# A change to a kernel

A Trainium2 kernel in Tile for eight cores. Each change is traced through the code before it is run; then its result is given, and at the end why.

## The inputs

From the reference program:

~~~python
D_MODEL = 1024
BATCH = 1
SEQ = 512
DEPTH = 1
GRID_W = 64
CTX_LEN = 256
HEAD_DIM = 64
NA_WIDTH = D_MODEL // 2
NA_HEADS = NA_WIDTH // HEAD_DIM
NA_ROWS = 8
NA_COLS = 16
CONV_CH = D_MODEL // 4
CONV_K = 3
FOURIER_WIDTH = D_MODEL - NA_WIDTH - CONV_CH
FOURIER_GROUPS = 4
FOURIER_GROUP_DIM = FOURIER_WIDTH // FOURIER_GROUPS
IN_WIDTH = 3 * NA_WIDTH + 3 * CONV_CH + FOURIER_WIDTH
N_EXPERTS = 16
CAPACITY_FACTOR = 2
EXPERT_HIDDEN = 256 * (-(-8 * D_MODEL // (3 * 256)))
N_MOD = 6
RMS_EPS = 1e-6
NEG_INF = -1e30
kernel_name = 'hybrid_na_conv_fourier_ec_block'
_drawn_inputs = setup_float32
def setup_float32(seed: int = 0) -> dict:
    key = jax.random.key(0)
    ks = jax.random.split(key, 20)
    d = D_MODEL
    nrm = lambda k, shape, s: jax.random.normal(k, shape, jnp.float32) * s
    return {
        'x': nrm(ks[0], (BATCH, SEQ, d), 1.0),
        'c': nrm(ks[1], (BATCH, d), 1.0),
        'ctx': nrm(ks[2], (BATCH, CTX_LEN, d), 1.0),
        'c_ctx': nrm(ks[3], (d,), 1.0),
        'w_mod': nrm(ks[4], (DEPTH, d, N_MOD * d), 0.5 * d ** -0.5),
        'b_mod': nrm(ks[5], (DEPTH, N_MOD * d), 0.02),
        'g_pre_mix': 1.0 + nrm(ks[6], (DEPTH, d), 0.05),
        'g_post_mix': 1.0 + nrm(ks[7], (DEPTH, d), 0.05),
        'g_pre_ffn': 1.0 + nrm(ks[8], (DEPTH, d), 0.05),
        'g_post_ffn': 1.0 + nrm(ks[9], (DEPTH, d), 0.05),
        'w_in': nrm(ks[10], (DEPTH, d, IN_WIDTH), d ** -0.5),
        'rpb': nrm(ks[11], (DEPTH, NA_HEADS, 2 * NA_ROWS - 1, 2 * NA_COLS - 1), 0.1),
        'conv_w': nrm(ks[12], (DEPTH, CONV_K, CONV_CH), CONV_K ** -0.5),
        'g_mix_out': 1.0 + nrm(ks[13], (DEPTH, d), 0.05),
        'w_out': nrm(ks[14], (DEPTH, d, d), d ** -0.5),
        'w_router': nrm(ks[15], (DEPTH, d, N_EXPERTS), d ** -0.5),
        'w_gate': nrm(ks[16], (DEPTH, N_EXPERTS, d, EXPERT_HIDDEN), d ** -0.5),
        'w_up': nrm(ks[17], (DEPTH, N_EXPERTS, d, EXPERT_HIDDEN), d ** -0.5),
        'w_down': nrm(ks[18], (DEPTH, N_EXPERTS, EXPERT_HIDDEN, d), EXPERT_HIDDEN ** -0.5),
    }
def setup_float32(seed=0):
    import zlib
    import numpy as np
    out = dict(_drawn_inputs(seed))
    spreads = {}
    factors = {'g_post_ffn': 3.803, 'rpb': 2.994}
    for name, (base, spread) in spreads.items():
        noise = np.random.default_rng([zlib.crc32(name.encode()), seed]).standard_normal(out[name].shape)
        drawn = base * np.exp(spread * noise) if base else spread * noise
        out[name] = jnp.asarray(drawn.astype(out[name].dtype))
    for name, factor in factors.items():
        out[name] = (out[name] * factor).astype(out[name].dtype)
    return out
def setup_inputs():
    return {k: jnp.asarray(v).astype(jnp.bfloat16) for k, v in setup_float32(0).items()}
~~~

## The kernel

This version passes the check below.

~~~python
import numpy as np
import concourse.bass as bass
from concourse import mybir
BF = mybir.dt.bfloat16
F32 = mybir.dt.float32
ALU = mybir.AluOpType
ACTF = mybir.ActivationFunctionType
AX = mybir.AxisListType
EPS = 1e-6
TINY = 1e-37
def input_shard_spec():
    a = ("core_a", "core_b", "hbm")
    return {
        "w_mod": (None, None, a),
        "w_gate": (None, a, None, None),
        "w_up": (None, a, None, None),
        "w_down": (None, a, None, None),
        "rpb": (None, a, None, None),
        "conv_w": (None, None, a),
    }
def _constants():
    p = np.arange(128)
    t2, ul, ur = np.meshgrid(np.arange(4), np.arange(16), np.arange(8), indexing="ij")
    t = (4 * (ur * 16 + ul) + t2).reshape(-1)
    ang = 2 * np.pi * ((p[:, None] * t[None, :]) % 512) / 512
    cf = np.concatenate([np.cos(ang), -np.sin(ang)], axis=1).astype(np.float32)
    c = np.arange(64)
    a2 = 2 * np.pi * ((c[:, None] * c[None, :]) % 64) / 64
    s = 1.0 / np.sqrt(32768.0)
    dft = np.stack(
        [np.concatenate([np.cos(a2)[:, h * 32:(h + 1) * 32], np.sin(a2)[:, h * 32:(h + 1) * 32]], axis=1) * s for h in range(2)]
    ).astype(np.float32)
    cl = p // 8
    j = np.arange(32)
    ckr = j - 8
    mask = np.zeros((128, 3, 32, 8), np.float32)
    for v, c0 in enumerate((0, 16, 48)):
        cq = c0 + cl
        cs = np.clip(cq - 8, 0, 48)
        ck = c0 + ckr
        ok = (ck[None, :] >= cs[:, None]) & (ck[None, :] < cs[:, None] + 16) & (ck[None, :] >= 0) & (ck[None, :] < 64)
        mask[:, v] = np.where(ok, 0.0, -1e30)[:, :, None]
    r = p % 8
    ohr = np.zeros((15, 8, 128), np.float32)
    for rk in range(8):
        ohr[rk - r + 7, rk, p] = 1.0
    return cf, dft, mask.reshape(128, 768), ohr.reshape(15, 1024)
def kernel(tc, ins, outs):
    import ml_dtypes
    nc = tc.nc
    V, A, T, G, SP = nc.vector, nc.scalar, nc.tensor, nc.gpsimd, nc.sync
    cf, dft, mask, ohr = _constants()
    cf_d = nc.inline_tensor(cf, name="cf_const")
    dft_d = nc.inline_tensor(dft, name="dft_const")
    mask_d = nc.inline_tensor(mask.astype(ml_dtypes.bfloat16), name="mask_const")
    ohr_d = nc.inline_tensor(ohr.astype(ml_dtypes.bfloat16), name="ohr_const")
    pid = nc.partition_id()
    groups = [list(range(8))]
    def bc(ap, shape):
        return ap.to_broadcast(shape)
    from contextlib import ExitStack
    es = ExitStack()
    with es:
        ARENA = 54 * 1024
        NS = 37
        TOP = 15
        RING = es.enter_context(tc.sbuf_pool(name="ring", bufs=1))
        AR = es.enter_context(tc.sbuf_pool(name="arena", bufs=1))
        PS = es.enter_context(tc.psum_pool(name="ps", bufs=1))
        placed = {False: [], True: []}
        def al(name, shape, dt, a, b, top=False):
            size = int(np.prod(shape[1:])) * (4 if dt == F32 else 2)
            size = -(-size // 32) * 32
            off = 0
            for o, s in sorted((o, s) for o, s, pa, pb in placed[top] if not (pb < a or b < pa)):
                if o - off >= size:
                    break
                off = max(off, o + s)
            assert off + size <= (TOP * 4096 if top else ARENA), (name, off + size)
            placed[top].append((off, size, a, b))
            if top:
                return RING.tile(list(shape), dt, name=name, tag=name, offset=NS * 4096 - off - size)
            return AR.tile(list(shape), dt, name=name, tag=name, offset=off)
        def ps(shape=(128, 512), dt=F32, acc=False):
            return PS.tile(list(shape), dt, name="ps", tag="acc" if acc else "ps", bufs=1 if acc else 7)
        END = 99
        bar = tc.no_sync_barrier
        def warm(n, src):
            p_ = ps()
            for _ in range(n):
                T.matmul(p_[:], idb[:], src, start=True, stop=True)
            bar()
        idf = al("idf", [128, 128], F32, 0, END)
        idb = al("idb", [128, 128], BF, 0, END)
        ones = al("ones", [128, 128], F32, 0, END)
        gmat = al("gmat", [128, 128], F32, 0, 6)
        epsc = al("epsc", [128, 1], F32, 0, END)
        dmy = al("dmy", [128, 1], F32, 0, END)
        io64 = al("io64", [64, 64], F32, 0, END)
        vec = al("vec", [128, 104], F32, 0, 6)
        vecc = al("vecc", [128, 16], F32, 0, 6)
        modall = al("modall", [128, 8, 12], F32, 0, 6)
        YR = al("YR", [128, 8, 64], F32, 0, 5.2)
        G1 = al("G1", [128, 8], F32, 0, END)
        A2 = al("A2", [128, 8], F32, 0, END)
        SH2 = al("SH2", [128, 8], F32, 0, END)
        G2 = al("G2", [128, 8], F32, 0, END)
        x1 = al("x1", [128, 8, 64], F32, 0, END)
        GA = al("GA", [128, 8], F32, 0, 6)
        two = al("two", [128, 1], F32, 0, 6)
        wrf = al("wrf", [128, 8, 16], F32, 0, 6)
        vst0 = al("vst0", [16, 128], BF, 0, 0, top=True)
        vstA = al("vstA", [56, 128], BF, 0, 0, top=True)
        vstB = al("vstB", [35, 128], BF, 0, 3)
        wmod = al("wmod", [128, 8, 768], BF, 0, 0, top=True)
        rpbs = al("rpbs", [15, 31], BF, 0, 0, top=True)
        ohrs = al("ohrs", [15, 8, 128], BF, 0, 0, top=True)
        dsel = al("dsel", [128, 16 * 136], BF, 0, 3.4, top=True)
        msk = al("msk", [128, 3, 256], BF, 0, 3.4, top=True)
        xr = al("xr", [128, 6, 1024], BF, 0, 2, top=True)
        w = al("w", [128, 8, 352], BF, 0, 2, top=True)
        cfs = al("cfs", [128, 1024], F32, 0, 4)
        dfts = al("dfts", [64, 64], F32, 0, 4)
        wrb = al("wrb", [128, 8, 16], BF, 0, 4)
        V.memset(vstB[:], 0.0)
        rows = lambda src: src.rearrange("(t p) -> t p", p=128)
        wmv = ins["w_mod"][0].rearrange("(t p) f -> p t f", p=128)
        G.memset(idf[:], 0.0)
        G.affine_select(out=idf[:], in_=idf[:], compare_op=ALU.not_equal, fill=1.0, base=0, pattern=[[-1, 128]], channel_multiplier=1)
        bar()
        first_exchange = ExitStack()
        cc = first_exchange.enter_context(tc.collective(replica_groups=groups, shared_outs=[modall[:], YR[:]], sems=2))
        A.dma_start(out=vst0[0:8, :], in_=rows(ins["c"][0]))
        A.dma_start(out=vst0[8:16, :], in_=rows(ins["c_ctx"]))
        bar()
        A.dma_start(out=wmod[:, 0:4], in_=wmv[:, 0:4])
        A.dma_start(out=wmod[:, 4:8], in_=wmv[:, 4:8])
        bar()
        A.dma_start(out=xr[:, 0:4, :], in_=ins["x"][0].rearrange("(i p) d -> p i d", p=128))
        SP.dma_start(out=rpbs[:], in_=ins["rpb"][0, 0])
        SP.dma_start(out=ohrs[:], in_=ohr_d[:, :].rearrange("d (k p) -> d k p", k=8))
        SP.dma_start(out=vstA[0:48, :], in_=rows(ins["b_mod"][0]))
        SP.dma_start(out=vstA[48:56, :], in_=rows(ins["g_pre_mix"][0]))
        win = ins["w_in"][0].rearrange("(t p) f -> p t f", p=128)
        for g in range(2):
            SP.dma_start(out=w[:, :, 64 * g:64 * g + 64], in_=win[:, :, bass.ds(pid * 64 + 512 * g, 64)])
        for i, nm in enumerate(("g_post_mix", "g_pre_ffn", "g_post_ffn")):
            G.dma_start(out=vstB[8 * i:8 * i + 8, :], in_=rows(ins[nm][0]))
        gm = ins["g_mix_out"][0]
        G.dma_start(out=vstB[24:32, 0:64], in_=gm[0:512].rearrange("(r p) -> r p", p=64))
        G.dma_start(out=vstB[24:32, 64:96], in_=gm[512:768].rearrange("(r p) -> r p", p=32))
        G.dma_start(out=vstB[24:32, 96:128], in_=gm[768:1024].rearrange("(r p) -> r p", p=32))
        G.dma_start(out=vstB[32:35, 0:32], in_=ins["conv_w"][0])
        V.memset(epsc[:], EPS)
        A.activation(dmy[:], epsc[:], ACTF.Exp)
        V.tensor_copy(idb[:], idf[:])
        V.memset(ones[:], 1.0 / 1024)
        V.memset(two[:], 2.0 / 1024)
        V.memset(gmat[:], 0.0)
        V.memset(gmat[0:64, 0:64], 1.0 / 512)
        V.memset(gmat[64:96, 64:96], 1.0 / 256)
        V.memset(gmat[96:128, 96:128], 1.0 / 256)
        V.memset(dsel[:], 0.0)
        G.tensor_copy(dsel[:].rearrange("p (c x) -> p c x", x=136)[:, :, 0:8], idb[:].rearrange("p (c i) -> p c i", i=8))
        G.iota(io64[:], pattern=[[1, 64]], base=0, channel_multiplier=0, allow_small_or_imprecise_dtypes=True)
        natrow = al("natrow", [128, 512], F32, 0, 5.3)
        natc = al("natc", [128, 8], F32, 0, 5.3)
        G.iota(natrow[:].rearrange("p (c r) -> p c r", r=8), pattern=[[1, 64], [64, 8]], base=0, channel_multiplier=0, allow_small_or_imprecise_dtypes=True)
        G.iota(natc[:], pattern=[[8, 8]], base=0, channel_multiplier=0, allow_small_or_imprecise_dtypes=True)
        eT = al("eT", [128, 8, 48], BF, 0, 3.4, top=True)
        V.memset(eT[:], 0.0)
        bar()
        pvt = ps((128, 16), BF)
        T.transpose(pvt[:], vst0[:], idb[0:16, 0:16])
        V.tensor_copy(vecc[:], pvt[:])
        ex = al("ex", [128, 16], F32, 0, 0)
        A.activation(ex[:], vecc[:], ACTF.Exp, scale=-1.0)
        V.tensor_scalar(ex[:], ex[:], 1.0, None, ALU.add)
        V.reciprocal(ex[:], ex[:])
        sil = al("sil", [128, 16], F32, 0, 0)
        V.tensor_tensor(sil[:], vecc[:], ex[:], ALU.mult)
        s4 = al("s4", [128, 8, 4], BF, 0, 0)
        sv = sil[:].rearrange("p (c t) -> p t c", c=2)
        V.tensor_copy(s4[:, :, 0:2], sv)
        V.tensor_tensor(s4[:, :, 2:4], sv, s4[:, :, 0:2], ALU.subtract)
        A.activation(dmy[:], ex[:, 0:1], ACTF.Sqrt, scale=0.0, bias=epsc[:])
        bar()
        pm = ps((128, 6, 4))
        for k in range(8):
            for b in range(6):
                T.matmul(
                    pm[:, b, :], wmod[:, k, b * 128:(b + 1) * 128], s4[:, k, :],
                    start=(k == 0 and b == 0), stop=(k == 7 and b == 5))
        pms = al("pms", [128, 6, 4], F32, 0, 0)
        V.tensor_copy(pms[:], pm[:])
        modl = al("modl", [128, 6, 2], F32, 0, 1)
        V.tensor_tensor(modl[:], pms[:, :, 0:2], pms[:, :, 2:4], ALU.add)
        bar()
        inc = cc.remote_dma_broadcast_einops(
            modall[:], modl[:].rearrange("p b c -> p (b c)"), remote_sem=cc.sems[0], repeat="R p f -> S p R f")
        flag = al("flag", [1, 8], F32, 0, END)
        modi = G.memset(flag[:], 0.0)
        bar()
        Y = al("Y", [128, 512], F32, 3, 5)
        first = SP.dma_start(out=w[:, :, 128:192], in_=win[:, :, bass.ds(pid * 64 + 1024, 64)])
        SP.dma_start(out=w[:, :, 192:256], in_=win[:, :, bass.ds((pid // 2) * 64 + 2304, 64)])
        for g in range(3):
            SP.dma_start(out=w[:, :, 256 + 32 * g:288 + 32 * g], in_=win[:, :, bass.ds(pid * 32 + 1536 + 256 * g, 32)])
        tc.add_manual_dep(
            first.ins, modi.ins.name,
            mybir.DependencyInfo(mybir.DependencyClass.Sync, mybir.DependencyReason.DATA),
            reason="the exchange of the modulation goes first",
        )
        SP.dma_start(out=xr[:, 4:6, :], in_=ins["ctx"][0].rearrange("(i p) d -> p i d", p=128))
        SP.dma_start(out=msk[:], in_=mask_d[:, :].rearrange("p (v f) -> p v f", v=3))
        SP.dma_start(out=dfts[:], in_=dft_d[bass.ds(pid % 2, 1), :, :].rearrange("a p f -> (a p) f"))
        SP.dma_start(out=wrb[:], in_=ins["w_router"][0].rearrange("(t p) e -> p t e", p=128))
        cfd = SP.dma_start(out=cfs[:], in_=cf_d[:, :])
        stream = [cfd]
        def wdma(out, in_):
            d = SP.dma_start(out=out, in_=in_)
            if len(stream) >= 3:
                tc.add_manual_dep(
                    d.ins, stream[-3].ins.name,
                    mybir.DependencyInfo(mybir.DependencyClass.Sync, mybir.DependencyReason.DATA),
                    reason="bounded depth of the weight stream",
                )
            stream.append(d)
        nslot = [0]
        def slot(shape, n=1):
            i = nslot[0]
            nslot[0] += n
            return RING.tile(shape, BF, name=f"wt{i}", tag=f"wt{i}", offset=(i % NS) * 4096)
        wov = ins["w_out"][0]
        wo = slot([128, 8, 1024], 4)
        SP.dma_start(out=wo[0:64], in_=wov[0:512].rearrange("(r p) d -> p r d", p=64))
        wdma(wo[64:96], wov[512:768].rearrange("(r p) d -> p r d", p=32))
        wdma(wo[96:128], wov[768:1024].rearrange("(r p) d -> p r d", p=32))
        NC = 11
        gt, ut, dt_, db = {}, {}, {}, {}
        jobs = []
        def load(store, key, shape, part, view):
            def job():
                t = slot(shape)
                wdma(t[:] if part is None else t[:, :part, :], view)
                store[key] = t
            jobs.append(job)
        def pump(upto):
            while jobs and nslot[0] < upto:
                jobs.pop(0)()
        def stream_expert(e):
            gv = ins["w_gate"][0, e].rearrange("(t p) f -> p t f", p=128)
            uv = ins["w_up"][0, e].rearrange("(t p) f -> p t f", p=128)
            dv = ins["w_down"][0, e].rearrange("(t p) d -> p t d", p=128)
            for ci in range(NC):
                j = 256 * ci
                for store, view in ((gt, gv), (ut, uv)):
                    load(store, (e, ci), [128, 8, 256], None, view[:, :, j:j + 256])
                if e == 0:
                    load(dt_, ci, [128, 2, 1024], None, dv[:, 2 * ci:2 * ci + 2, :])
            if e == 1:
                for cb in range(4):
                    for f0 in range(0, 22, 8):
                        f1 = min(22, f0 + 8)
                        load(db, (cb, f0 // 8), [128, 8, 256], f1 - f0, dv[:, f0:f1, cb * 256:cb * 256 + 256])
        stream_expert(0)
        stream_expert(1)
        pump(NS - TOP)
        with first_exchange:
            cc.wait_inc(cc.sems[0], inc, acquire=[modall[:]])
            pe_ = ps((128, 8, 31))
            for rk in range(8):
                T.matmul(pe_[:, rk, :], ohrs[:, rk, :], rpbs[:], start=True, stop=True)
            V.tensor_copy(eT[:, :, 8:39], pe_[:])
            pbb = ps((128, 32, 8), acc=True)
            def shift(cl):
                s = 15 - cl
                T.matmul(
                    pbb[:], dsel[:, cl * 128:cl * 128 + 128], eT[:, :, s:s + 32].rearrange("p r j -> p j r"),
                    start=(cl == 0), stop=(cl == 15))
            for cl in range(10):
                shift(cl)
            BB = al("BB", [128, 3, 256], BF, 0, 4)
            pvt = ps((128, 56), BF)
            T.transpose(pvt[:], vstA[:], idb[0:56, 0:56])
            V.tensor_copy(vec[:, 0:56], pvt[:])
            bmod, gpre = vec[:, 0:48], vec[:, 48:56]
            bar()
            xT = al("xT", [128, 8, 512], BF, 1, 3.4, top=True)
            cT = al("cT", [128, 8, 256], BF, 1, 3.1, top=True)
            junk = al("junk", [128, 1024], BF, 1, 2, top=True)
            for k in range(8):
                pt = ps((128, 512), BF)
                for i in range(4):
                    T.transpose(pt[:, i * 128:(i + 1) * 128], xr[:, i, k * 128:(k + 1) * 128], idb[:])
                (A.copy if k % 2 else V.tensor_copy)(xT[:, k, :].rearrange("p (c r) -> p r c", r=8), pt[:].rearrange("p (r c) -> p r c", r=8))
            bar()
            mod = al("mod", [128, 48, 2], F32, 1, 4)
            V.tensor_tensor(
                mod[:], modall[:].rearrange("p r (b c) -> p (r b) c", c=2),
                bc(bmod.unsqueeze(2), [128, 48, 2]), ALU.add)
            a1 = al("a1", [128, 2, 8], F32, 1, 2, top=True)
            for c in range(2):
                V.scalar_tensor_tensor(a1[:, c, :], mod[:, 8:16, c], 1.0, gpre, ALU.add, ALU.mult)
            bar()
            wh = al("wh", [128, 8, 352], BF, 1, 3.4, top=True)
            wl = al("wl", [128, 8, 352], BF, 1, 3.4, top=True)
            wch = al("wch", [128, 8, 128], BF, 1, 3.1, top=True)
            wcl = al("wcl", [128, 8, 128], BF, 1, 3.1, top=True)
            for c0, c1 in ((0, 192), (192, 352)):
                for k in range(8):
                    A.activation(wh[:, k, c0:c1], w[:, k, c0:c1], ACTF.Copy, scale=a1[:, 0, k:k + 1])
                    V.scalar_tensor_tensor(
                        wl[:, k, c0:c1], w[:, k, c0:c1], a1[:, 0, k:k + 1], wh[:, k, c0:c1], ALU.mult, ALU.subtract)
                    if c0 == 0:
                        G.tensor_scalar(wch[:, k, :], w[:, k, 64:192], a1[:, 1, k:k + 1], None, ALU.mult)
                bar()
            for k in range(0, 8, 2):
                pt = ps((128, 2, 256), BF)
                for kk in range(2):
                    for i in range(2):
                        T.transpose(pt[:, kk, i * 128:(i + 1) * 128], xr[:, 4 + i, (k + kk) * 128:(k + kk + 1) * 128], idb[:])
                V.tensor_copy(cT[:, k:k + 2, :], pt[:])
            bar()
            ss = al("ss", [128, 6], F32, 1, 2, top=True)
            rs = al("rs", [128, 6], F32, 1, 2, top=True)
            R = al("R", [128, 768], F32, 1, 3.4, top=True)
            junk2 = al("junk2", [128, 1024], BF, 1, 2, top=True)
            for i in range(5):
                A.activation(junk[:], xr[:, i, :], ACTF.Square, accum_out=ss[:, i:i + 1])
            for k in range(8):
                V.scalar_tensor_tensor(wcl[:, k, :], w[:, k, 64:192], a1[:, 1, k:k + 1], wch[:, k, :], ALU.mult, ALU.subtract)
            for i in range(5, 6):
                V.scalar_tensor_tensor(junk2[:], xr[:, i, :], 1.0, xr[:, i, :], ALU.mult, ALU.mult, accum_out=ss[:, i:i + 1])
            bar()
            shl = al("shl", [128, 8, 2, 2], BF, 1, 2, top=True)
            V.tensor_copy(shl[:, :, :, 0], mod[:, 0:8, :])
            V.tensor_tensor(shl[:, :, :, 1], mod[:, 0:8, :], shl[:, :, :, 0], ALU.subtract)
            A.activation(rs[:], ss[:], ACTF.Sqrt, bias=epsc[:], scale=1.0 / 1024)
            bar()
            A.activation(dmy[:], ss[:, 0:1], ACTF.Exp, scale=0.0)
            bar()
            cols = ((0, 128, 0), (128, 256, 0), (256, 352, 0), (64, 192, 1))
            pg = {}
            def project(gi):
                c0, c1, which = cols[gi]
                n = c1 - c0
                pp = ps((128, 256 if which else 512))
                hi, lo, src = (wch, wcl, cT) if which else (wh, wl, xT)
                o0 = 0 if which else c0
                for k in range(8):
                    T.matmul(pp[0:n, :], hi[:, k, o0:o0 + n], src[:, k, :], start=(k == 0), stop=False)
                    T.matmul(pp[0:n, :], lo[:, k, o0:o0 + n], src[:, k, :], start=False, stop=(k == 7))
                pg[gi] = pp
                bar()
            tA = al("tA", [128, 512], F32, 3, 3.1, top=True)
            tD = al("tD", [128, 256], F32, 3.1, 3.2, top=True)
            tB = al("tB", [128, 512], F32, 3.2, 3.3, top=True)
            tC = al("tC", [96, 512], F32, 3.4, 4, top=True)
            qT = al("qT", [64, 512], F32, 3, 4, top=True)
            kT = al("kT", [64, 640], F32, 3, 4, top=True)
            kcT = al("kcT", [64, 256], F32, 3, 4)
            vT = al("vT", [64, 640], F32, 3, 4, top=True)
            vcT = al("vcT", [64, 256], F32, 3, 4)
            fT = al("fT", [64, 512], F32, 3, 4, top=True)
            project(0)
            project(1)
            project(3)
            for t in (kT, vT):
                G.memset(t[:, 0:64], 0.0)
                G.memset(t[:, 576:640], 0.0)
            for cl in range(10, 16):
                shift(cl)
            bar()
            rsi = al("rsi", [128, 6], F32, 1, 3, top=True)
            V.reciprocal(rsi[:], rs[:])
            pr = ps()
            for i in range(4):
                T.matmul(pr[:, i * 128:(i + 1) * 128], bc(rsi[:, i:i + 1], [128, 128]), idf[:], start=True, stop=True)
            A.copy(R[:, 0:512].rearrange("p (c r) -> p r c", r=8), pr[:].rearrange("p (r c) -> p r c", r=8))
            pr2 = ps((128, 256))
            for i in range(2):
                T.matmul(pr2[:, i * 128:(i + 1) * 128], bc(rsi[:, 4 + i:5 + i], [128, 128]), idf[:], start=True, stop=True)
            A.copy(R[:, 512:768], pr2[:])
            bar()
            pb = ps((128, 4, 2))
            bias = al("bias", [128, 4], F32, 2, 4)
            for gi, (c0, c1, which) in enumerate(cols):
                for k in range(8):
                    T.matmul(pb[0:c1 - c0, gi, :], w[:, k, c0:c1], shl[:, k, which, :], start=(k == 0), stop=(k == 7))
            for gi, (c0, c1, which) in enumerate(cols):
                n = c1 - c0
                V.tensor_reduce(bias[0:n, gi:gi + 1], pb[0:n, gi, :], AX.X, ALU.add)
            bar()
            project(2)
            V.tensor_tensor(tA[:], pg[0][:], R[:, 0:512], ALU.mult)
            A.activation(kT[:, 64:576], tA[64:128, :], ACTF.Identity, bias=bias[64:128, 0:1])
            V.tensor_scalar(qT[:], tA[0:64, :], bias[0:64, 0:1], 0.125, ALU.add, ALU.mult)
            V.tensor_tensor(tD[:], pg[3][:], R[:, 512:768], ALU.mult)
            V.tensor_scalar(kcT[:], tD[0:64, :], bias[0:64, 3:4], None, ALU.add)
            A.activation(vcT[:], tD[64:128, :], ACTF.Identity, bias=bias[64:128, 3:4])
            V.tensor_tensor(tB[:], pg[1][:], R[:, 0:512], ALU.mult)
            V.tensor_scalar(vT[:, 64:576], tB[0:64, :], bias[0:64, 1:2], None, ALU.add)
            A.activation(
                fT[:].rearrange("p (r c) -> p c r", r=8), tB[64:128, :].rearrange("p (c r) -> p c r", r=8),
                ACTF.Identity, bias=bias[64:128, 1:2])
            bar()
            V.tensor_tensor(
                BB[:], bc(pbb[:].rearrange("p j r -> p (j r)").unsqueeze(1), [128, 3, 256]), msk[:], ALU.add)
            V.tensor_tensor(tC[:], pg[2][0:96, :], R[0:96, 0:512], ALU.mult)
            xm = al("xm", [128, 8, 64], BF, 3, END)
            G.tensor_copy(xm[:], xT[:, :, bass.ds(pid * 64, 64)])
            G.tensor_copy(wrf[:], wrb[:])
            pvt = ps((128, 35), BF)
            T.transpose(pvt[:], vstB[:], idb[0:35, 0:35])
            V.tensor_copy(vec[:, 56:91], pvt[:])
            gpost, gpf, gpo = (vec[:, 56 + 8 * i:64 + 8 * i] for i in range(3))
            gmx = vec[:, 80:88]
            cw = vec[0:32, 88:91]
            bar()
            pS = []
            def score(b):
                p_ = ps()
                T.matmul(p_[:, 0:256], qT[:, b * 128:(b + 1) * 128], kT[:, b * 128:b * 128 + 256], start=True, stop=False)
                T.matmul(p_[:, 0:256], idb[:], BB[:, (0, 1, 1, 2)[b], :], start=False, stop=True)
                T.matmul(p_[:, 256:512], qT[:, b * 128:(b + 1) * 128], kcT[:], start=True, stop=True)
                pS.append(p_)
                bar()
            score(0)
            score(1)
            pv = ps((128, 7, 64))
            for jx in range(5):
                T.transpose(pv[:, jx, :], vT[:, jx * 128:(jx + 1) * 128], idf[0:64, 0:64])
            for jx in range(2):
                T.transpose(pv[:, 5 + jx, :], vcT[:, jx * 128:(jx + 1) * 128], idf[0:64, 0:64])
            bar()
            score(2)
            score(3)
            pd = ps((128, 4, 64))
            for a in range(4):
                T.matmul(pd[:, a, :], fT[:, a * 128:(a + 1) * 128], dfts[:], start=True, stop=True)
            bar()
            bgS = al("bgS", [32, 512], F32, 3.6, 4, top=True)
            cgS = al("cgS", [32, 512], F32, 3.6, 4, top=True)
            uS = al("uS", [32, 512], F32, 3.6, 4, top=True)
            zp = al("zp", [32, 514], F32, 3.6, 4, top=True)
            A.activation(cgS[:], tC[32:64, :], ACTF.Identity, bias=bias[32:64, 2:3])
            A.activation(uS[:], tC[64:96, :], ACTF.Identity, bias=bias[64:96, 2:3])
            G.memset(zp[:, 0:1], 0.0)
            G.memset(zp[:, 513:514], 0.0)
            G.tensor_tensor(
                zp[:, 1:513].rearrange("p (r c) -> p c r", r=8), cgS[:].rearrange("p (c r) -> p c r", r=8),
                uS[:].rearrange("p (c r) -> p c r", r=8), ALU.mult)
            G.tensor_scalar(bgS[:], tC[0:32, :], bias[0:32, 2:3], None, ALU.add)
            vk = al("vk", [128, 7, 64], F32, 3.4, 4)
            sS, mx, sm = [], [], []
            for b in range(4):
                mx.append(al(f"mx{b}", [128, 1], F32, 3, 4))
                sm.append(al(f"sm{b}", [128, 1], F32, 3, 4))
                sS.append(al(f"sS{b}", [128, 512], F32, 3.3, 4, top=True))
            def top(b):
                V.tensor_reduce(mx[b][:], pS[b][:], AX.X, ALU.max, negate=True)
                A.activation(sS[b][:], pS[b][:], ACTF.Exp, bias=mx[b][:], accum_out=sm[b][:])
                bar()
            def norm(b):
                V.reciprocal(sm[b][:], sm[b][:])
                V.tensor_scalar(sS[b][:], sS[b][:], sm[b][:], None, ALU.mult)
                bar()
            pna = ps((64, 512), acc=True)
            sTs = [al(f"sT{b}", [128, 512], F32, 4, 4, top=True) for b in range(4)]
            pTs = {}
            def attend(b):
                pT = pTs[b] = ps()
                for c in range(4):
                    T.transpose(pT[:, c * 128:(c + 1) * 128], sS[b][:, c * 128:(c + 1) * 128], idf[:])
                bar()
            def evac(b):
                (V.tensor_copy if b == 0 else A.copy)(sTs[b][:], pTs[b][:])
                bar()
            def values(b):
                for c, vi in enumerate((b, b + 1, 5, 6)):
                    T.matmul(pna[:, b * 128:(b + 1) * 128], vk[:, vi, :], sTs[b][:, c * 128:(c + 1) * 128], start=(c == 0), stop=(c == 3))
                bar()
            top(0)
            top(1)
            norm(0)
            V.tensor_copy(vk[:], pv[:])
            attend(0)
            top(2)
            norm(1)
            evac(0)
            attend(1)
            top(3)
            norm(2)
            evac(1)
            values(0)
            attend(2)
            norm(3)
            evac(2)
            values(1)
            attend(3)
            evac(3)
            values(2)
            ds_ = al("ds", [128, 4, 64], F32, 4, 4, top=True)
            V.tensor_copy(ds_[:], pd[:])
            ef = al("ef", [128, 2, 64], F32, 4, 4, top=True)
            gh = al("gh", [128, 2, 64], F32, 4, 4, top=True)
            V.tensor_tensor(ef[:], ds_[:, 0:2, :], ds_[:, 2:4, :], ALU.add)
            V.tensor_tensor(gh[:], ds_[:, 0:2, :], ds_[:, 2:4, :], ALU.subtract)
            ab = al("ab", [128, 4, 64], F32, 4, 4, top=True)
            V.tensor_tensor(ab[:, 0, :], ef[:, 0, :], ef[:, 1, :], ALU.add)
            V.tensor_tensor(ab[:, 2, :], ef[:, 0, :], ef[:, 1, :], ALU.subtract)
            V.tensor_tensor(ab[:, 1, 0:32], gh[:, 0, 0:32], gh[:, 1, 32:64], ALU.subtract)
            V.tensor_tensor(ab[:, 1, 32:64], gh[:, 0, 32:64], gh[:, 1, 0:32], ALU.add)
            V.tensor_tensor(ab[:, 3, 0:32], gh[:, 0, 0:32], gh[:, 1, 32:64], ALU.add)
            V.tensor_tensor(ab[:, 3, 32:64], gh[:, 0, 32:64], gh[:, 1, 0:32], ALU.subtract)
            pf = ps((32, 4, 128))
            for t2 in range(4):
                T.matmul(pf[:, t2, :], ab[:, t2, 0:32], cfs[:, t2 * 128:(t2 + 1) * 128], start=True, stop=False)
                T.matmul(pf[:, t2, :], ab[:, t2, 32:64], cfs[:, 512 + t2 * 128:512 + (t2 + 1) * 128], start=False, stop=True)
            bar()
            zc = al("zc", [32, 512], F32, 3.6, 4, top=True)
            V.tensor_scalar(zc[:], zp[:, 0:512], cw[:, 0:1], None, ALU.mult)
            V.scalar_tensor_tensor(zc[:], zp[:, 1:513], cw[:, 1:2], zc[:], ALU.mult, ALU.add)
            V.scalar_tensor_tensor(zc[:], zp[:, 2:514], cw[:, 2:3], zc[:], ALU.mult, ALU.add)
            V.tensor_tensor(
                Y[64:96, :].rearrange("p (c r) -> p c r", r=8), bgS[:].rearrange("p (c r) -> p c r", r=8),
                zc[:].rearrange("p (r c) -> p c r", r=8), ALU.mult)
            A.copy(
                Y[96:128, :].rearrange("p (l t r) -> p t l r", t=4, r=8),
                pf[:].rearrange("p t (l r) -> p t l r", r=8))
            values(3)
            V.tensor_copy(Y[0:64, :], pna[:])
            A.activation(dmy[:], sTs[3][:, 0:1], ACTF.Sqrt, scale=0.0, bias=epsc[:])
            bar()
            pump(NS)
            inc = cc.remote_dma_broadcast_einops(YR[:], Y[:], remote_sem=cc.sems[1], rearrange="R p (S t) -> S p R t")
            cc.wait_inc(cc.sems[1], inc, acquire=[YR[:]])
        HG = al("HG", [64, 8, 1024], BF, 5, 6)
        AF = al("AF", [64, 8, 2], F32, 5, 7)
        with tc.collective(replica_groups=groups, shared_outs=[AF[:], HG[:]], sems=2) as cc:
            def ot(v):
                return bc(v.unsqueeze(1), [128, 8, 64])
            def od(v):
                return bc(v.unsqueeze(2), [128, 8, 64])
            V.tensor_tensor(G1[:], mod[:, 16:24, 0], gpost, ALU.mult)
            V.scalar_tensor_tensor(A2[:], mod[:, 32:40, 0], 1.0, gpf, ALU.add, ALU.mult)
            V.tensor_tensor(GA[:], G1[:], A2[:], ALU.mult)
            V.tensor_copy(SH2[:], mod[:, 24:32, 0])
            V.tensor_tensor(G2[:], mod[:, 40:48, 0], gpo, ALU.mult)
            xA = al("xA", [128, 8, 64], F32, 5, 5.3)
            xsq = al("xsq", [128, 8, 64], F32, 5, 5.1)
            V.tensor_tensor(xA[:], xm[:], od(A2[:]), ALU.mult)
            A.activation(xsq[:], xm[:], ACTF.Square)
            pc = ps((64, 16))
            for d in range(8):
                T.matmul(pc[:], bc(SH2[:, d:d + 1], [128, 64]), wrf[:, d, :], start=(d == 0), stop=(d == 7))
            shr = al("shr", [64, 16], F32, 5, 6)
            A.copy(shr[:], pc[:])
            px_ = ps((64, 16))
            for d in range(8):
                T.matmul(px_[:], xA[:, d, :], wrf[:, d, :], start=(d == 0), stop=(d == 7))
            xr_ = al("xAwr", [64, 16], F32, 5, 6)
            A.copy(xr_[:], px_[:])
            def colsum(src, col):
                p_ = ps((64, 1))
                for d in range(8):
                    T.matmul(p_[:], src[:, d, :], col, start=(d == 0), stop=(d == 7))
                return p_
            p_ = colsum(xsq, ones[:, 0:1])
            sxx = al("sxx", [64, 1], F32, 5, 6)
            A.copy(sxx[:], p_[:])
            xAT = al("xAT", [64, 1024], F32, 5, 6)
            natd = al("natd", [128, 1], F32, 4, 5)
            pt64 = ps((64, 1))
            T.matmul(pt64[:], natrow[0:1, 0:64], ones[0:1, 0:1], start=True, stop=True)
            for hh in range(2):
                A.activation(natd[hh * 64:hh * 64 + 64, 0:1], pt64[:], ACTF.Copy, scale=1024.0)
            V.tensor_scalar(natc[:], natc[:], natd[:, 0:1], None, ALU.add)
            bar()
            warm(4, wo[:, 0, 0:512])
            sq = al("sq", [128, 8, 64], F32, 5.15, 5.45)
            sr = al("sr", [128, 64], F32, 5.15, 5.2)
            rgr = al("rgr", [128, 64], F32, 5.15, 5.3)
            yn = al("yn", [128, 8, 64], F32, 5.15, 5.3)
            yhl = al("yhl", [128, 2, 8, 64], BF, 5.15, 5.3)
            A.activation(sq[:], YR[:], ACTF.Square)
            V.tensor_tensor(yn[:], YR[:], od(gmx), ALU.mult)
            V.tensor_reduce(sr[:], sq[:].rearrange("p r t -> p t r"), AX.X, ALU.add)
            pq = ps((128, 64))
            T.matmul(pq[:], gmat[:], sr[:], start=True, stop=True)
            A.activation(rgr[:], pq[:], ACTF.Sqrt, bias=epsc[:])
            V.reciprocal(rgr[:], rgr[:])
            bar()
            pxt = []
            for q in range(2):
                p_ = ps((64, 512))
                for dd in range(4):
                    T.transpose(p_[:, dd * 128:(dd + 1) * 128], xA[:, 4 * q + dd, :], idf[:])
                pxt.append(p_)
            warm(3, wo[:, 0, 0:512])
            V.tensor_tensor(yn[:], yn[:], ot(rgr[:]), ALU.mult)
            A.copy(yhl[:, 0], yn[:])
            V.tensor_tensor(yhl[:, 1], yn[:], yhl[:, 0], ALU.subtract)
            bar()
            mt = al("mt", [128, 8, 512], BF, 5.2, 6)
            for r in range(8):
                V.tensor_scalar(mt[:, r, :], natrow[:], natc[:, r:r + 1], -TINY, ALU.is_lt, ALU.mult)
            for q in range(2):
                A.copy(xAT[:, q * 512:q * 512 + 512], pxt[q][:])
            po = ps((128, 8, 64), acc=True)
            for h in range(2):
                for d in range(8):
                    for r in range(8):
                        T.matmul(
                            po[:, d, :], wo[:, r, d * 128:(d + 1) * 128], yhl[:, h, r, :],
                            start=(r == 0 and h == 0 and d == 0), stop=(r == 7 and h == 1 and d == 7))
            bar()
            pump(NS + 4)
            uA = al("uA", [128, 8, 64], F32, 5.4, 5.5)
            ux = al("ux", [128, 8, 64], F32, 5.4, 5.5)
            usq = al("usq", [128, 8, 64], F32, 5.4, 5.5)
            A.activation(sq[:], po[:], ACTF.Square)
            V.tensor_tensor(x1[:], po[:], od(G1[:]), ALU.mult)
            V.tensor_tensor(uA[:], x1[:], od(A2[:]), ALU.mult)
            A.activation(usq[:], x1[:], ACTF.Square)
            bar()
            spo = colsum(sq, ones[:, 0:1])
            rg = al("rg", [64, 1], F32, 5.4, END)
            A.activation(rg[:], spo[:], ACTF.Sqrt, bias=epsc[0:64])
            pl = ps((64, 16))
            for d in range(8):
                T.matmul(pl[:], uA[:, d, :], wrf[:, d, :], start=(d == 0), stop=(d == 7))
            bar()
            sru = al("sru", [128, 64], F32, 5.4, 5.5)
            srx = al("srx", [128, 64], F32, 5.4, 5.5)
            V.tensor_tensor(ux[:], x1[:], xm[:], ALU.mult)
            V.tensor_reduce(sru[:], usq[:].rearrange("p r t -> p t r"), AX.X, ALU.add)
            V.reciprocal(rg[:], rg[:])
            V.tensor_reduce(srx[:], ux[:].rearrange("p r t -> p t r"), AX.X, ALU.add)
            suu = ps((64, 1))
            T.matmul(suu[:], sru[:], ones[:, 0:1], start=True, stop=True)
            sux = ps((64, 1))
            T.matmul(sux[:], srx[:], two[:, 0:1], start=True, stop=True)
            bar()
            pUT = []
            for q in range(2):
                p_ = ps((64, 512))
                for dd in range(4):
                    T.transpose(p_[:, dd * 128:(dd + 1) * 128], uA[:, 4 * q + dd, :], idf[:])
                pUT.append(p_)
            bar()
            warm(14, mt[:, 0, :])
            ms = al("ms", [64, 1], F32, 5.6, 6)
            rc1 = al("rc1", [64, 1], F32, 5.6, 6)
            lg = al("lg", [64, 16], F32, 5.6, 6)
            lm = al("lm", [64, 1], F32, 5.6, 6)
            aff = al("aff", [64, 16], F32, 5, 6)
            ls = al("ls", [64, 1], F32, 5.6, 6)
            V.tensor_copy(lm[:], sux[:])
            V.scalar_tensor_tensor(ms[:], suu[:], rg[:], lm[:], ALU.mult, ALU.add)
            V.scalar_tensor_tensor(ms[:], ms[:], rg[:], sxx[:], ALU.mult, ALU.add)
            A.activation(rc1[:], ms[:], ACTF.Sqrt, bias=epsc[0:64])
            A.activation(dmy[0:64], rc1[:], ACTF.Exp, scale=0.0)
            V.scalar_tensor_tensor(lg[:], pl[:], rg[:], xr_[:], ALU.mult, ALU.add)
            V.reciprocal(rc1[:], rc1[:])
            V.scalar_tensor_tensor(lg[:], lg[:], rc1[:], shr[:], ALU.mult, ALU.add)
            V.tensor_reduce(lm[:], lg[:], AX.X, ALU.max, negate=True)
            bar()
            A.activation(aff[:], lg[:], ACTF.Exp, bias=lm[:], accum_out=ls[:])
            y2 = al("y2", [64, 1024], F32, 5.6, 6)
            hm = al("hm", [64, 1024], BF, 5.6, 6)
            V.scalar_tensor_tensor(y2[:, 0:512], pUT[0][:], rg[:], xAT[:, 0:512], ALU.mult, ALU.add)
            V.reciprocal(ls[:], ls[:])
            V.tensor_scalar(aff[:], aff[:], ls[:], None, ALU.mult)
            bar()
            inc = cc.remote_dma_broadcast_einops(AF[:], aff[:], remote_sem=cc.sems[0], rearrange="R p (S e) -> S p R e")
            cc.wait_inc(cc.sems[0], inc, acquire=[AF[:]])
            A.activation(hm[:, 0:512], y2[:, 0:512], ACTF.Copy, scale=rc1[:])
            V.scalar_tensor_tensor(y2[:, 512:1024], pUT[1][:], rg[:], xAT[:, 512:1024], ALU.mult, ALU.add)
            A.activation(hm[:, 512:1024], y2[:, 512:1024], ACTF.Copy, scale=rc1[:])
            A.activation(dmy[0:64], y2[:, 1023:1024], ACTF.Silu, scale=0.0)
            inc = cc.remote_dma_broadcast_einops(HG[:], hm[:], remote_sem=cc.sems[1], repeat="R p f -> S p R f")
            cc.wait_inc(cc.sems[1], inc, acquire=[HG[:]])
            bar()
            acol = al("acol", [128, 8], F32, 6, 6)
            for e in range(2):
                V.tensor_copy(acol[e * 64:(e + 1) * 64, :], AF[:, :, e])
            pa = ps()
            for r in range(8):
                for e in range(2):
                    T.matmul(
                        pa[e * 64:(e + 1) * 64, r * 64:(r + 1) * 64], bc(AF[:, r, e:e + 1], [64, 64]), idf[0:64, 0:64],
                        start=True, stop=True)
            bar()
            warm(16, mt[:, 0, :])
            rank = al("rank", [128, 8], F32, 6, 6)
            jk = [al(f"jk{i}", [128, 512], BF, 6, 6) for i in range(2)]
            for r in range(8):
                V.scalar_tensor_tensor(
                    jk[r % 2][:], pa[:], acol[:, r:r + 1], mt[:, r, :], ALU.subtract, ALU.is_gt, accum_out=rank[:, r:r + 1])
            rk2 = al("rk2", [64, 2, 8], F32, 6, 6)
            S = al("S", [64, 2, 8, 64], BF, 6, 7)
            xsT = al("xsT", [128, 2, 8, 64], BF, 6, END)
            Sg = al("Sg", [64, 8, 2, 64], BF, 6, 7)
            def select(e):
                V.tensor_tensor(
                    S[:, e], bc(io64[:].unsqueeze(1), [64, 8, 64]), bc(rk2[:, e, :].unsqueeze(2), [64, 8, 64]), ALU.is_equal)
            def gather(e):
                px = ps((128, 8, 64))
                for d in range(8):
                    for r in range(8):
                        T.matmul(px[:, d, :], HG[:, r, d * 128:(d + 1) * 128], S[:, e, r, :], start=(r == 0), stop=(r == 7))
                V.tensor_tensor(xsT[:, e], px[:], od(SH2[:]), ALU.add)
            V.tensor_copy(rk2[:, 0, :], rank[0:64, :])
            select(0)
            A.copy(rk2[:, 1, :], rank[64:128, :])
            select(1)
            bar()
            gather(0)
            bar()
            for e in range(2):
                G.tensor_tensor(Sg[:, :, e, :], S[:, e], bc(AF[:, :, e].unsqueeze(2), [64, 8, 64]), ALU.mult)
        pump(10 ** 6)
        OG = [al(f"OG{cb}", [128, 8, 256], BF, 7, END) for cb in range(4)]
        SGm = al("SGm", [128, 8, 64], BF, 7, END)
        hid1 = al("hid1", [128, 22, 64], BF, 7, END)
        slr = [al(f"sl{i}", [128, 2, 64], F32, 7, END) for i in range(2)]
        hidr = [al(f"hq{i}", [128, 2, 64], BF, 7, END) for i in range(2)]
        oT = al("oT", [128, 8, 64], BF, 7, END)
        oS = al("oS", [128, 1024], BF, 7, END)
        sgT = al("sgT", [128, 512], BF, 7, END)
        x1t = al("x1t", [64, 1024], F32, 7, END)
        g2t = al("g2t", [64, 1024], F32, 7, END)
        def gate_up(e, ci):
            pgu = ps((128, 2, 2, 64))
            for wi, store in enumerate((gt, ut)):
                t = store[e, ci]
                for f in range(2):
                    for k in range(8):
                        T.matmul(pgu[:, wi, f, :], t[:, k, f * 128:(f + 1) * 128], xsT[:, e, k, :], start=(k == 0), stop=(k == 7))
            sl = slr[ci % 2]
            A.activation(sl[:], pgu[:, 0], ACTF.Silu)
            hid = hidr[ci % 2][:] if e == 0 else hid1[:, 2 * ci:2 * ci + 2, :]
            V.tensor_tensor(hid, sl[:], pgu[:, 1], ALU.mult)
            return hid
        def token_rows(q):
            sl_ = slice(q * 512, q * 512 + 512)
            p0 = ps((64, 512), BF)
            p1 = ps((64, 512))
            p2 = ps((64, 512))
            for dd in range(4):
                d = 4 * q + dd
                c_ = slice(dd * 128, dd * 128 + 128)
                T.transpose(p0[:, c_], xm[:, d, :], idb[:])
                T.transpose(p1[:, c_], x1[:, d, :], idf[:])
                T.matmul(p2[:, c_], bc(G2[:, d:d + 1], [128, 64]), idf[:], start=True, stop=True)
            A.copy(x1t[:, sl_], p0[:])
            V.scalar_tensor_tensor(x1t[:, sl_], p1[:], rg[:], x1t[:, sl_], ALU.mult, ALU.add)
            A.copy(g2t[:, sl_], p2[:])
        with tc.collective(replica_groups=groups, shared_outs=[t[:] for t in OG] + [SGm[:]], sems=9) as cc:
            pD0 = ps((128, 8, 64), acc=True)
            def down0(ci, hid):
                t = dt_[ci]
                for f in range(2):
                    for d in range(8):
                        T.matmul(pD0[:, d, :], t[:, f, d * 128:(d + 1) * 128], hid[:, f, :], start=(ci == 0 and f == 0 and d == 0), stop=(ci == NC - 1 and f == 1 and d == 7))
            hid = gate_up(0, 0)
            for ci in range(NC):
                nxt = gate_up(0, ci + 1) if ci + 1 < NC else None
                down0(ci, hid)
                hid = nxt
                if ci == 1:
                    gather(1)
                if ci == 2:
                    pst = ps((128, 8, 64), BF)
                    for r in range(8):
                        T.transpose(pst[:, r, :], Sg[:, r, :, :].rearrange("p e s -> p (e s)"), idb[0:64, 0:64])
                    V.tensor_copy(sgT[:], pst[:].rearrange("p r t -> p (r t)"))
                    inc = cc.remote_dma_broadcast_einops(SGm[:], sgT[:], remote_sem=cc.sems[0], rearrange="R p (S t) -> S p R t")
                    cc.wait_inc(cc.sems[0], inc, acquire=[SGm[:]])
            V.tensor_copy(oT[:], pD0[:])
            hid = gate_up(1, 0)
            pot = ps((64, 1024), BF)
            for d in range(8):
                T.transpose(pot[:, d * 128:(d + 1) * 128], oT[:, d, :], idb[:])
            V.tensor_copy(oS[0:64, :], pot[:])
            for cb in range(4):
                inc = cc.remote_dma_broadcast_einops(
                    OG[cb][0:64], oS[0:64, cb * 256:cb * 256 + 256], remote_sem=cc.sems[1 + cb], repeat="R p f -> S p R f")
                cc.wait_inc(cc.sems[1 + cb], inc, acquire=[OG[cb][0:64]])
            for ci in range(1, NC):
                gate_up(1, ci)
                if ci in (2, 4):
                    token_rows(ci // 2 - 1)
            A.activation(dmy[:], hid1[:, 21, 0:1], ACTF.Sqrt, scale=0.0, bias=epsc[:])
            fs = al("fs", [64, 4], F32, 7, END)
            jf = al("jf", [64, 256], F32, 7, END)
            for cb in range(4):
                pD = ps((128, 256))
                for f in range(22):
                    t, fi = db[cb, f // 8], f % 8
                    T.matmul(pD[64:128, :], hid1[:, f, :], t[:, fi, :], start=(f == 0), stop=(f == 21))
                V.tensor_copy(oS[64:128, cb * 256:cb * 256 + 256], pD[64:128, :])
                inc = cc.remote_dma_broadcast_einops(
                    OG[cb][64:128], oS[64:128, cb * 256:cb * 256 + 256], remote_sem=cc.sems[5 + cb], repeat="R p f -> S p R f")
                cc.wait_inc(cc.sems[5 + cb], inc, acquire=[OG[cb][64:128]])
            fr = al("fr", [64, 1], F32, 7, END)
            ob = al("ob", [64, 1024], BF, 7, END)
            for cb in range(4):
                pF = ps((64, 256))
                for r in range(8):
                    T.matmul(pF[:], SGm[:, r, :], OG[cb][:, r, :], start=(r == 0), stop=(r == 7))
                A.activation(jf[:], pF[:], ACTF.Square, accum_out=fs[:, cb:cb + 1])
                V.tensor_tensor(g2t[:, cb * 256:cb * 256 + 256], pF[:], g2t[:, cb * 256:cb * 256 + 256], ALU.mult)
        O = slot([64, 8, 1024], 4)
        with tc.collective(replica_groups=groups, shared_outs=[O[:]], sems=1) as cc:
            V.tensor_reduce(fr[:], fs[:], AX.X, ALU.add)
            A.activation(fr[:], fr[:], ACTF.Sqrt, bias=epsc[0:64], scale=1.0 / 1024)
            V.reciprocal(fr[:], fr[:])
            for q in range(2):
                sl_ = slice(q * 512, q * 512 + 512)
                V.scalar_tensor_tensor(ob[:, sl_], g2t[:, sl_], fr[:], x1t[:, sl_], ALU.mult, ALU.add)
            inc = cc.remote_dma_broadcast_einops(O[:], ob[:], remote_sem=cc.sems[0], repeat="R p f -> S p R f")
            cc.wait_inc(cc.sems[0], inc, acquire=[O[:]])
        ov = outs[0][0].rearrange("(r R l) d -> l r R d", r=8, R=8)
        for l in range(8):
            (SP, A)[l % 2].dma_start(out=ov[l], in_=O[l * 8:(l + 1) * 8, :, :])
~~~

## The check

Each version is built for the chip and then run in the instruction-level simulator with its race detector on. The run must end, and the outputs must be finite and agree with the reference within bounds. A version can fail by a data race, a semaphore race, a deadlock, NaN or inf, wrong values, a read of memory that it has not written, or a refusal by the build. The simulator fills memory that was never written with NaN and refuses most reads of bytes that still belong to an earlier tile. Tile gives a tile its slot at its first write; tiles of one tag take their slots in the order in which the code first writes them, while other ready work may be reordered; a deadlock over slots is found when the kernel is built. The race detector takes semaphore waits and drains, with what follows from them, as order. Queue order serves between TensorE's matmuls and transposes, except in the row-tile case below; on another engine it does not order a compute instruction's write after an earlier compute instruction's read, whatever the distance. It also counts as data races, when nothing orders them, two engines on one PSUM bank and 32-partition quadrant, reads included; two matmuls from different row tiles of one tiling mode into one bank and quadrant; and two Pool instructions in which different Q7 cores both read or both write the same 16 partitions, the cores being counted from each operand's start partition. A wait on an engine's compute instruction covers its earlier compute instructions. Most reads of SBUF or PSUM bytes last written under another tensor's name are refused, padding included.

## Change 1, to the kernel above

~~~diff
--- before.py
+++ after.py
@@ -110,7 +110,7 @@
         two = al("two", [128, 1], F32, 0, 6)
         wrf = al("wrf", [128, 8, 16], F32, 0, 6)
         vst0 = al("vst0", [16, 128], BF, 0, 0, top=True)
-        vstA = al("vstA", [56, 128], BF, 0, 0, top=True)
+        vstA = al("vstA", [56, 128], BF, 0, 1, top=True)
         vstB = al("vstB", [35, 128], BF, 0, 3)
         wmod = al("wmod", [128, 8, 768], BF, 0, 0, top=True)
         rpbs = al("rpbs", [15, 31], BF, 0, 0, top=True)
@@ -198,8 +198,11 @@
         bar()
         inc = cc.remote_dma_broadcast_einops(
             modall[:], modl[:].rearrange("p b c -> p (b c)"), remote_sem=cc.sems[0], repeat="R p f -> S p R f")
-        flag = al("flag", [1, 8], F32, 0, END)
-        modi = G.memset(flag[:], 0.0)
+        bar()
+        pe_ = ps((128, 8, 31))
+        for rk in range(8):
+            T.matmul(pe_[:, rk, :], ohrs[:, rk, :], rpbs[:], start=True, stop=True)
+        modi = V.tensor_copy(eT[:, :, 8:39], pe_[:])
         bar()
         Y = al("Y", [128, 512], F32, 3, 5)
         first = SP.dma_start(out=w[:, :, 128:192], in_=win[:, :, bass.ds(pid * 64 + 1024, 64)])
@@ -268,24 +271,16 @@
         pump(NS - TOP)
         with first_exchange:
             cc.wait_inc(cc.sems[0], inc, acquire=[modall[:]])
-            pe_ = ps((128, 8, 31))
-            for rk in range(8):
-                T.matmul(pe_[:, rk, :], ohrs[:, rk, :], rpbs[:], start=True, stop=True)
-            V.tensor_copy(eT[:, :, 8:39], pe_[:])
             pbb = ps((128, 32, 8), acc=True)
             def shift(cl):
                 s = 15 - cl
                 T.matmul(
                     pbb[:], dsel[:, cl * 128:cl * 128 + 128], eT[:, :, s:s + 32].rearrange("p r j -> p j r"),
                     start=(cl == 0), stop=(cl == 15))
-            for cl in range(10):
+            for cl in range(9):
                 shift(cl)
+            bar()
             BB = al("BB", [128, 3, 256], BF, 0, 4)
-            pvt = ps((128, 56), BF)
-            T.transpose(pvt[:], vstA[:], idb[0:56, 0:56])
-            V.tensor_copy(vec[:, 0:56], pvt[:])
-            bmod, gpre = vec[:, 0:48], vec[:, 48:56]
-            bar()
             xT = al("xT", [128, 8, 512], BF, 1, 3.4, top=True)
             cT = al("cT", [128, 8, 256], BF, 1, 3.1, top=True)
             junk = al("junk", [128, 1024], BF, 1, 2, top=True)
@@ -294,6 +289,11 @@
                 for i in range(4):
                     T.transpose(pt[:, i * 128:(i + 1) * 128], xr[:, i, k * 128:(k + 1) * 128], idb[:])
                 (A.copy if k % 2 else V.tensor_copy)(xT[:, k, :].rearrange("p (c r) -> p r c", r=8), pt[:].rearrange("p (r c) -> p r c", r=8))
+            bar()
+            pvt = ps((128, 56), BF)
+            T.transpose(pvt[:], vstA[:], idb[0:56, 0:56])
+            V.tensor_copy(vec[:, 0:56], pvt[:])
+            bmod, gpre = vec[:, 0:48], vec[:, 48:56]
             bar()
             mod = al("mod", [128, 48, 2], F32, 1, 4)
             V.tensor_tensor(
@@ -369,7 +369,7 @@
             for t in (kT, vT):
                 G.memset(t[:, 0:64], 0.0)
                 G.memset(t[:, 576:640], 0.0)
-            for cl in range(10, 16):
+            for cl in range(9, 16):
                 shift(cl)
             bar()
             rsi = al("rsi", [128, 6], F32, 1, 3, top=True)
~~~

### Trace

1. The hunks in order.
   - `vstA` in the RING top area: lifetime 0..0 becomes 0..1.
   - The `flag` tile and its `G.memset` go. A `bar()`, the eight `pe_` matmuls (one "ps" bank) and the copy into `eT[:, :, 8:39]` come in after the broadcast. `modi` is now that Vector copy.
   - The old `pe_` block goes. `range(10)` becomes `range(9)` for `shift` into `pbb` (tag "acc"), with a `bar()` after it. The `pvt` transpose, the `vec[:, 0:56]` copy and the names `bmod, gpre` leave this place.
   - The same `pvt` block returns after the `xT` transposes, with a `bar()`.
   - The later shift loop starts at 9.

2. Top area, `vstA` 0..1. First fit by hand in bytes: vst0 0-256, vstA 256-512, wmod 512-12800, rpbs 12800-12864, ohrs 12864-14912, dsel 14912-19264, msk -20800, xr -33088, w -38720, eT -39488. Phase 1: xT (8192) must now miss vstA and takes 512-8704; cT 8704-12800; junk 12800-14848, which fits below dsel at 14912. a1 takes 0-64, wh 39488-45120, wl -50752, wch -52800, wcl -54848, ss 64-96, rs 96-128, R -57920, junk2 -59968, shl 128-192, rsi 192-224. The peak is 59968 of 61440, so it fits by 1472 bytes.

3. Later phases of the top area. tA 12800-14848, tD 20800-21824, tB and then tC at 8704-10752, qT 21824-23872, kT -26432, vT -28992, fT -31040. bgS 0-2048, cgS -4096, uS -6144, zp (2080) 6144-8224, below tC at 8704. sS0 10752-12800, sS1 12800-14848, sS2 31040-33088, sS3 -35136; the sT tiles find the freed dsel, msk and wh ranges. No assertion trips.

4. Does a new overlap hold a tile whose reader comes after the new owner's first write? vstA's last reader is the moved transpose; nothing of phase 1 lies on 256-512, and bgS, which does, is written much later. xT and cT lie on wmod, last read by the `pm` matmuls. junk lies on rpbs and ohrs, whose last reader `pe_` is now earlier than before. a1, ss, rs and shl lie on vst0, read by the first transpose. zp lies on xT, whose last readers (`project(2)`, the `xm` copy) precede it. Every old reader precedes the new writer in the code, so the slot waits point backwards only.

5. Arena after `flag` goes. natc ends at 14720; ex, sil, s4, pms, modl fill 14720-15072. `flag` held 15072-15104 for good and forced Y to 15104; now Y (3..5) takes 14720-16768. BB 16768-18304, mod -18688, kcT -19712, vcT -20736, bias -20768, xm 20768-21792. In phase 5, HG 21792-38176, xAT -42272 (the gap 16768-20768 is 4000, short of 4096), mt 42272-50464.

6. Phase 6 is the tight one. aff 18816-18880, rg 14144-14176, jk1 14176-15200, S 15200-17248. xsT (2048) finds no gap before 50464 and takes 50464-52512; Sg takes 52512-54560. The limit is 55296, so 736 bytes are left. With `flag` present the same walk ends at 52864, so the layout tightened. Phase 7 has 21792-50464 free apart from smaller gaps; OG1-3 take 12288 of it, oS 2048, x1t and g2t 8192, ob 2048. That fits.

7. Y now lies on modl, the source of the first remote broadcast. Could Y be written while that DMA still reads modl? Y's first write is in the last attention part, behind `cc.wait_inc(cc.sems[0], inc, acquire=[modall[:]])` through mod, a1, wh and the projections; the broadcast reaches every core, this one included, so modall's arrival implies that modl was read. The broadcast is also a tracked access of modl, on which its release depends. Closed.

8. `modi` as a Vector copy. The first SP DMA into `w[:, :, 128:192]` waits for it. The copy waits for the `pe_` matmuls, which wait for the DMAs of `rpbs` and `ohrs`; both are issued on SP before `first`. The copy also follows the mod work on Vector, fed by the ACT-queue loads of vst0 and wmod. Nothing in that chain waits for `first` or a later SP entry, so there is no cycle. The removed memset wrote a tile that nobody reads, and no line relied on the Pool wait for data.

9. The moved `pe_`. ohrs and rpbs are loaded under their own names. The eight outputs take disjoint 31-column strips, 992 bytes, in one bank. Each `start=True` clears bits, not data; the Trainium skill's PSUM page says exactly that, and none of the strips accumulates afterwards. eT's memset and its copy are both on Vector and are tracked as a write after a write. `shift` reads eT later on TensorE with a tracked dependency. `pe_` has its own "ps" buffer out of 7, and its only reader is the copy, so there is no bank collision with pm.

10. The shift split. cl runs 0..8, start at 0; then 9..15, stop at 15. All 16 are issued once, with s from 15 down to 0 and the slice s:s+32 at most 47 of 48. Between the parts pbb's "acc" bank sees no other first matmul, since the other acc tiles come later. The sum keeps its bits.

11. The moved `pvt`. Are `bmod, gpre` defined before use? `mod` uses bmod and a1 uses gpre, both after the new place. The transpose takes idb[0:56, 0:56] with 56 rows, bf16 to bf16. Its "ps" slot follows eight `pt` tiles, each freed by one copy on ACT or Vector that waits only on its own transposes. `pvt`'s own copy waits only on its transpose, so the rotation cannot lock. Transposes with 56 and 128 rows meet in one bank only across a slot release, which waits for the evacuating copy. vec's other columns, 56:91, are filled later as before.

12. The added `bar()` calls order scheduling only; each stands at a place where all producers are already in the code.

13. Weighing: no fault was found. The riskiest new access is Y written over the broadcast's source modl, closed by the `wait_inc` on `cc.sems[0]` that Y's whole chain follows; next comes the late read of vstA, closed by its 256-byte range kept clear of phase 1. The forecast is a pass.

Verdict before the run: it passes the check (chance of passing: 90 in 100).

### Result

The version passed the check.

## Why change 1 passed

A near version deadlocked:

~~~text
concourse.bass_interp.DeadlockException: Deadlock detected!
Tile xT_335 (needed by I-343, InstTensorCopy from kernel.py::291) is waiting for a slot of tag 'xT' (without tag= or offset=, a tile's tag is its name) of pool 'ring' (bufs=1); live tiles on the bytes of that tag's free slots: vstA_130.
Tile ps_380 (needed by I-381, InstMatmult from kernel.py::290) is waiting for a slot of tag 'ps' (without tag= or offset=, a tile's tag is its name) of pool 'ps' (bufs=7); all of that tag's slots are held by ps_338, ps_344, ps_350, ps_356, ps_362, ps_368, ps_374.
If the tiles on a line above must be live at the same time, raise bufs= for their tag or give some of them another tag.
[cut]
~~~

From that version to this one:

~~~diff
--- before.py
+++ after.py
@@ -111,5 +111,5 @@
         wrf = al("wrf", [128, 8, 16], F32, 0, 6)
         vst0 = al("vst0", [16, 128], BF, 0, 0, top=True)
-        vstA = al("vstA", [56, 128], BF, 0, 0, top=True)
+        vstA = al("vstA", [56, 128], BF, 0, 1, top=True)
         vstB = al("vstB", [35, 128], BF, 0, 3)
         wmod = al("wmod", [128, 8, 768], BF, 0, 0, top=True)
~~~

The most fragile place is the late read of `vstA`. `T.transpose(pvt[:], vstA[:], idb[0:56, 0:56])` now stands after the loop whose copies write `xT`. What keeps it right is `vstA = al("vstA", [56, 128], BF, 0, 1, top=True)`: `al` avoids only tiles whose lifetimes overlap, and `xT` starts at 1, so it must leave `vstA`'s bytes 256-512 and lands at 512-8704, over `wmod`.

With the lifetime 0..0, `al` puts `xT` at 0-8192, over `vstA`. The first copy into `xT` then needs `vstA` released, and its release needs the transpose. That transpose needs the "ps" tile `pvt`, which comes after eight `pt` tiles, while "ps" has seven slots. No `pt` is freed until its copy into `xT` runs, so the eighth waits and `pvt` behind it. The message names both halves: `xT_335` waits for bytes held by `vstA_130`, and `ps_380` waits for a slot with seven tiles holding all of them.

The two versions differ only in that lifetime. The deciding rules come from the code's `al` and from the check's text: a tile gets its slot at its first write, and tiles of one tag in code order. The near version gave no program, so nothing reached a chip.

The trace in hindsight. The forecast was right, and steps 2 and 4 decided it: `xT` is kept off `vstA`'s 256-512. Step 11 is false in "freed by one copy on ACT or Vector that waits only on its own transposes": the first copy into `xT` also waits for `xT`'s bytes, here those of `wmod`; in the near version the same kind of wait, on the bytes of `vstA`, closed the lock. Step 3 is false in "freed dsel, msk and wh ranges": `sT3` takes 35136-37184, inside the old `w` range 33088-38720. Step 7, and step 13 after it, take too much from the arrival of `modall`: the count on `cc.sems[0]` shows that every sender's push has reached this core, not that this core's pushes to its peers have finished reading `modl`, and `cc.wait_inc` itself holds no engine but makes later accesses of `modall` wait. What closes the reuse is step 7's other reason, that the release of `modl` depends on the broadcast. The other sums recount, 54560 and 52864 included. The pass settles in the simulator the reuse of `modl`'s bytes by `Y` and the order through `modi`.

To carry over. When a read moves later in a kernel whose tiles are placed by hand-written lifetimes, extend the lifetime of the tile it reads, and check whether a tile first written before that read lands on its bytes while anything holds the read behind that write, such as a slot queued behind it or a `bar()` between them.
